# A change to a kernel

A Trainium2 kernel in raw Bass. Each change is traced through the code before it is run; then its result is given, and at the end why.

## The inputs

From the reference program:

~~~python
D_MODEL = 1024
BATCH = 1
SEQ = 512
DEPTH = 1
GRID_W = 64
N_HEADS = 8
HEAD_DIM = 64
ATTN_WIDTH = N_HEADS * HEAD_DIM
CONV_WIDTH = D_MODEL // 2
CONV_K = 3
WIN_ROWS_MAX = 8
WIN_COLS = 16
Q_COL_BLOCK = 16
KEY_COL_SPAN = 32
D_FF = 4 * D_MODEL
EPS = 1e-6
NEG_INF = -1e30
PROJ_SPLITS = [ATTN_WIDTH, ATTN_WIDTH, ATTN_WIDTH, CONV_WIDTH, CONV_WIDTH, CONV_WIDTH, D_MODEL]
PROJ_WIDTH = 3 * ATTN_WIDTH + 3 * CONV_WIDTH + 2 * D_MODEL
DEPTH_2 = 2
N_A_LAYERS = DEPTH_2 // 2
N_B_LAYERS = DEPTH_2 - N_A_LAYERS
D_FF_2 = 2816
RMS_EPS = 1e-6
RWKV_HEAD = 64
RWKV_HEADS = D_MODEL // RWKV_HEAD
DECAY_LORA = 64
AAA_LORA = 64
GATE_LORA = 128
GN_EPS = 64e-5
ATT_HEAD = 64
Q_HEADS = D_MODEL // ATT_HEAD
KV_HEADS = 4
GROUP = Q_HEADS // KV_HEADS
WINDOW = 128
BLOCK = 128
KV_WIDTH = KV_HEADS * ATT_HEAD
MASK_VALUE = -1e30
_drawn_inputs = setup_inputs
def setup_inputs(seed=0):
    out = dict(first_inputs(seed))
    for name, value in second_inputs(seed + 1).items():
        if name != "x":
            out[name + "_2"] = value
    return out
def setup_inputs(seed=0):
    import zlib
    import numpy as np
    out = dict(_drawn_inputs(seed))
    spreads = {}
    factors = {'q_norm_g': 8.0,
     'k_norm_g': 8.0,
     'rwkv_w1_2': 8.0,
     'rwkv_w2_2': 8.0,
     'rwkv_gn_b_2': 3.492,
     'attn_b_q_2': 8.0}
    for name, (base, spread) in spreads.items():
        noise = np.random.default_rng([zlib.crc32(name.encode()), seed]).standard_normal(out[name].shape)
        drawn = base * np.exp(spread * noise) if base else spread * noise
        out[name] = __import__('jax').numpy.asarray(drawn.astype(out[name].dtype))
    for name, factor in factors.items():
        out[name] = (out[name] * factor).astype(out[name].dtype)
    return out
~~~

## The kernel

This version passes the check below. Parts that the changes do not touch are left out, as marked.

~~~python
from contextlib import ExitStack
import numpy as np
from concourse import mybir
from concourse.alu_op_type import AluOpType as ALU
F32 = mybir.dt.float32
F32R = mybir.dt.float32r
ACT = mybir.ActivationFunctionType
AX_X = mybir.AxisListType.X
P = 128
T = 512
D = 1024
NT = D // P
SLAB = 2048
EPS = 1e-6
GN_EPS = 64e-5
# ... lines 16 to 31 left out
FIRST = {}
_n = 0
for _name, _k in _PARTS:
    FIRST[_name] = _n
    _n += _k
SLABS = _n
# ... lines 38 to 43 left out
    VEC[_name] = _v
    _v += _k
NVEC = _v
# ... lines 47 to 53 stand in the diff
NCST = _c0
def constants():
    c = np.zeros((P, NCST), np.float32)
# ... lines 57 to 62 left out
    for j in range(8):
        c[i, CST["sel"] + 16 * j + 2 * j + i // 64] = 1
    c[:, CST["mean"]] = 1 / D
    r, k = (i % 64)[:, None], np.arange(64)[None, :]
# ... lines 67 to 72 stand in the diff
        c[:, CST[f"lev{n}"]:CST[f"lev{n}"] + 64] = -(((r // s) % 2 == 1) & (k // s == r // s - 1)).astype(np.float32)
    return c
def spread_rows():
# ... lines 76 to 98 left out
def build(nc, x_in, stream, vec_in, cst_in, spread_in, restart_in, bias_in, mask_in, swa_in,
          x_out):
    ctx = ExitStack()
    with ctx:
# ... lines 103 to 111 left out
        work = sb("work", [P, 24, T])
        scratch = sb("scratch", [P, 4, T])
# ... lines 114 to 123 left out
        act_hi = nc.alloc_sbuf_tensor_at("act_hi", [P, NT, T], F32R, offset=base)
        act_lo = nc.alloc_sbuf_tensor_at("act_lo", [P, NT, T], F32R, offset=base + 8 * T * 4)
        hid_hi = nc.alloc_sbuf_tensor_at("hid_hi", [P, NT, T], F32R, offset=base + 16 * T * 4)
        hid_lo = nc.alloc_sbuf_tensor_at("hid_lo", [P, NT, T], F32R, offset=base + 24 * T * 4)
        ps = ctx.enter_context(nc.psum_tensor("ps", [P, 8, 512], F32))
        spill = nc.dram_tensor("spill", [8, P, NT, T], F32).ap()
        R_, K_, V_, LW_, A_, G_, Y_, BON_ = range(8)
        S = {n: sem(n) for n in (
# ... lines 132 to 136 left out
            "qk_sq", "qk_sum", "qk_mean", "qk_root", "qk_recip", "qk_bcast", "qk_done",
            "at_s", "at_max", "at_exp", "at_p", "at_pt", "at_ptsb", "at_vblk", "at_vt", "at_vtok", "at_o", "at_osb", "vtok_mm", "vtok_out",
            "t_made", "mix_made", "mix_hi", "mix_lo", "lora_mm", "lora_lo", "lora_out", "lora_g_out", "spilled",
# ... lines 140 to 147 stand in the diff
        def c(name, a=0, n=None, p0=0, p1=P):
            n = n if n is not None else {"ident": 128, "ones": 128, "blk64": 128, "blk1": 128, "sel": 16}.get(name, 64)
            return cst[p0:p1, CST[name] + a:CST[name] + a + n]
        def vec(name, k=0):
            return vecs[:, VEC[name] + k:VEC[name] + k + 1]
# ... lines 153 to 156 left out
        yflat = ybuf[:].rearrange("p k t -> p (k t)")
        def qk_squares(j):
            return area[:, (16 if j < 4 else 20) + j, :]
        spread, rows16, restart = yflat[:, 0:1024], yflat[0:16, 1024:1536], yflat[:, 1536:2048]
        rows16b = scratch[0:16, 2, :]
# ... lines 162 to 188 left out
        made = 0
# ... lines 190 to 192 left out
        AFTER_POST = {"ffn0_post": "lora", "mixer0_post": "ffn1_in0", "ffn1_post": "kv", "ffn2_post": "q2",
# ... lines 194 to 199 left out
        made = 0
# ... lines 201 to 210 left out
        STEPS = (16, 32)
        aflat = area[:].rearrange("p k t -> p (k t)")
        v_tiles = area[:, 24:32, :]
# ... lines 214 to 219 stand in the diff
        def in_a(m):
            return scratch[:, 3, :] if m % 2 == 0 else work[:, 21, :]
        def rw(name, m):
            if name in BY_TILE:
                return area[:, BY_TILE[name] + 8 * (m % 2), :]
            if name == "v":
                return area[:, 22 + m % 2, :]
            if name == "XT":
                return area[:, 6 + m % 2, :]
            if name[:2] == "LY":
                return work[:, 16 + int(name[2]), :]
            return area[:, SHARED[name], :]
        def before_turns(tile, level):
            return tile.rearrange("p (a b s) -> p a b s", b=2, s=2 << level)[:, :, 0, :]
        def after_turns(tile, level):
# ... lines 235 to 250 stand in the diff
        for n in range(5):
            NEEDS[f"LX{n}"] = (f"LY{n}", f"LT{n - 1}" if n else "KabT")
            NEEDS[f"LT{n}"] = (f"LY{n}", f"LT{n - 1}" if n else "KabT")
            if n:
                NEEDS[f"LY{n}"] = (f"LX{n - 1}",)
        JOB, OUT, BANK, BANK_BEFORE = {}, {}, {}, {}
# ... lines 257 to 273 stand in the diff
            k = work[64 * h:64 * h + 64, 4 + t // 4, :].rearrange("p (r c) -> p r c", c=64)
            return [k[:, :, NA_KEY0[t % 4]:NA_KEY0[t % 4] + 32]]
        def swa_q(t, h):
# ... lines 277 to 286 left out
        def _(sp):
            sp.dma_start(vecs[:], vec_in).then_inc(S["vecs_loaded"], 16)
            sp.dma_start(w_raw[:, 0, :], stream[0]).then_inc(raw_loaded[0], 16)
            sp.dma_start(x[:, 0:4, :], x_in[:, 0:4, :]).then_inc(S["x_loaded"], 16)
            sp.dma_start(x[:, 4:8, :], x_in[:, 4:8, :]).then_inc(S["x2_loaded"], 16)
            sp.dma_start(w_raw[:, 1, :], stream[1]).then_inc(raw_loaded[1], 16)
            sp.dma_start(cst[:], cst_in).then_inc(S["consts_loaded"], 16)
            sp.dma_start(work[:, 12:24, :], bias_in).then_inc(S["bias_loaded"], 16)
            sp.dma_start(area[:, 24:26, :].rearrange("p k t -> p (k t)")[:, 0:768], mask_in).then_inc(S["bias_loaded"], 16)
            def raw(begin, end):
                with sp.Fori(begin, end) as i:
# ... lines 298 to 303 stand in the diff
                sp.dma_start(IN_LW, spill[LW_][:, m]).then_inc(S["lw_loaded"], 16)
                if m >= 2:
                    sp.wait_ge(S["prep_done"], m - 1)
                sp.dma_start(in_a(m), spill[A_][:, m]).then_inc(S["a_loaded"], 16)
                sp.wait_ge(S["rk_made"], m)
                sp.dma_start(IN_K, spill[K_][:, m]).then_inc(S["k_loaded"], 16)
                sp.dma_start(IN_R, spill[R_][:, m]).then_inc(S["r_loaded"], 16)
                if m >= 2:
# ... lines 312 to 319 stand in the diff
            tt = nc.gpsimd.tensor_tensor
            def lo(n, s):
                pool.wait_ge(S["hi_made"], n + 1)
                tt(w_lo[:, s, :], w_raw[:, s, :], w_hi[:, s, :].bitcast(F32), ALU.subtract).then_inc(S["lo_made"], 1)
            def split(first, end):
# ... lines 325 to 330 left out
            def lo_by_halves(n, count):
                pool.wait_ge(S["hi_half"], count)
# ... lines 333 to 337 left out
            def rwkv_pool():
                pool.wait_ge(S["v_spilled"], 64)
                for m in range(1, NT):
# ... lines 341 to 347 left out
                    if m >= 2:
                        pool.wait_ge(S["dve_jobs"], OUT["Q", m - 2][1])
# ... lines 350 to 353 left out
                    tt(rw("dg", m).rearrange("p (n t) -> p n t", t=CH), c("eye").unsqueeze(1).broadcast_to([P, NCH, 64]),
                       grown[:, :, 64:65].broadcast_to([P, NCH, 64]), ALU.mult)
                    pool.wait_ge(S["dve_jobs"], OUT["spread", m][1])
                    tt(b, kkc, in_a(m), ALU.mult)
                    tt(rw("KK", m).rearrange("p (n t) -> p n t", t=CH), kkc.rearrange("p (n t) -> p n t", t=CH), grown[:, :, 0:64],
# ... lines 359 to 364 stand in the diff
                end = FIRST[AFTER_POST[name]] + 1 if name in AFTER_POST else SLABS - 1
# ... lines 366 to 372 stand in the diff
                    lo(end, 1)
                if name in WEIGHTS_EARLY:
                    lo_by_halves(end, WEIGHTS_EARLY[name] + 1)
                    done = end + 1
                for k in range(0, NT, 2) if name in PRE_AFTER else range(NT if name in AFTER_POST else 5):
                    pool.wait_ge(S["t_scaled"], T_BEFORE[name] + (k // 2 if name in PRE_AFTER else k) + 1)
                    tt(x[:, k, :], x[:, k, :], work[:, k, :], ALU.add).then_inc(S["x_made"], 1)
        @block.tensor
        def _(pe):
            mm = nc.tensor.matmul
            def slab_start(first, i, s):
                pe.wait_ge(S["lo_made"], i * 2 + (first + s + 1))
                if first or not isinstance(i, int):
                    pe.wait_ge(banks_free[s], i + first // 2)
            def slab(first, i, s, hi, lo, kt=8, middle=None, early=None, half=None):
                slab_start(first, i, s)
                for m in range(2):
                    for k in range(kt):
                        inst = product(s, m, k, hi, lo, k == kt - 1)
                        if m == 0 and k == 1 and early is not None:
                            early()
                    if m == 0 and half is not None:
                        inst.then_inc(half, 1)
# ... lines 396 to 406 stand in the diff
                with pe.Fori(begin, count // 2) as i:
                    for s in range(2):
                        slab(first, i, s, hi, lo, kt=kt)
            def eager_slab(first, hi, lo, kt, wait_tile):
                slab_start(first, 0, 0)
                for k in range(kt):
                    wait_tile(k)
                    for m in range(2):
                        inst = product(0, m, k, hi, lo, k == kt - 1)
                inst.then_inc(S["slab_mm"], 1)
# ... lines 417 to 420 left out
            def eager_out(key, first, kt):
                def pair_made(k):
# ... lines 423 to 425 left out
                    elif k % 2 == 0:
                        pe.wait_ge(banks_free[1], (first - kt) // 2 + k // 2 + 1)
                eager_slab(first, hid_hi, hid_lo, kt, pair_made)
            def pre_slabs(name, first, count, hi=act_hi, lo=act_lo):
                eager_slab(first, hi, lo, NT, lambda k: pe.wait_ge(S["ulo_made"], NT * SPLIT_NO[name] + k + 1))
                if name == "first":
                    pe.wait_ge(S["consts_loaded"], 16)
# ... lines 433 to 440 stand in the diff
                        else:
                            slab(first, i, s, hi, lo, kt=kt, half=S["half_mm"] if i + s == 2 else None)
                pe.wait_ge(S["sq_added"], NORM[name] + 1)
                sum_of(name, 0, True, False)
                sum_of(name, 1, False, False)
                pe.wait_ge(S["sq_made"], 4 * NORM[name] + 4)
                sum_of(name, 7, False, True).then_inc(S["sum_mm"], 1)
                stay_warm(1)
                spread_rms(name)
                stay_warm(4)
# ... lines 451 to 453 left out
            def wide_slab(first, s, hi, lo, k0):
                slab_start(first, 0, s)
                for m in range(4):
                    for k in range(4):
                        a = k * 512 + m * 128
                        wh, wl = w_hi[:, s, a:a + 128], w_lo[:, s, a:a + 128]
# ... lines 460 to 476 left out
            def ffn(f):
                for cn, kt in enumerate(FFN_CHUNKS):
# ... lines 479 to 488 left out
                    else:
                        post_slabs(f"ffn{f}_post", first + kt, hid_hi, hid_lo, kt=kt,
                                   eager=lambda: eager_out(key, first + kt, kt))
# ... lines 492 to 547 left out
                return inst
            def rwkv_job(kind, m):
                chunk = lambda tile, n: tile[:, 64 * n:64 * n + 64]
# ... lines 551 to 559 stand in the diff
                    half = out[:, 32 * n:32 * n + 32]
                    if kind[:2] == "LY":
                        inst = by_head(half, chunk(rw("KabT", m), n), before_turns(chunk(rw("X", m), n), int(kind[2])))
# ... lines 563 to 567 left out
                    elif kind == "y":
                        if n:
                            inst = by_head(chunk(out, n), state_of(n), chunk(rw("Q", m), n))
# ... lines 571 to 587 stand in the diff
                    if kind == "KabT":
                        pe.wait_ge(S["prep_done"], m + 1)
                    if kind == "vT":
                        pe.wait_ge(S["v_loaded"], 16 * (m + 1))
# ... lines 592 to 600 stand in the diff
                for m in range(NT):
                    pe.wait_ge(S["kk_sq"], m + 1)
                    inst = mm(ps[0:16, 7, :], c("sel", 16 * m), work[:, m, :], start=(m == 0), stop=(m == NT - 1))
# ... lines 604 to 612 left out
            def qk_spread(j):
                if j >= 4:
                    pe.wait_ge(S["qk_done"], j - 3)
                mm(ps[:, 4 + j % 4, :], spread[0:16, 128 * j:128 * j + 128], rows16, start=True, stop=True).then_inc(S["qk_bcast"], 1)
# ... lines 617 to 657 left out
            for j, (col, hi, lo) in enumerate(((0, act_hi, act_lo), (0, hid_hi, hid_lo), (128, act_hi, act_lo))):
                for k in range(NT):
                    pe.wait_ge(S["mix_lo"], NT * j + k + 1)
                    a = k * 256 + col
                    wh, wl = w_hi[:, 0, a:a + 128], w_lo[:, 0, a:a + 128]
# ... lines 663 to 668 left out
            for j in range(24):
# ... lines 670 to 675 left out
                wh, wl = w_hi[:, 1, a:a + 128], w_lo[:, 1, a:a + 128]
# ... lines 677 to 680 left out
                inst.then_inc(S["lora_mm"] if j < 23 else S["slab_mm"], 1)
            pe.wait_ge(S["banks1_free"], FIRST["r"] // 2)
            for name, j, hi, lo in (("r", 3, act_hi, act_lo), ("k", 4, hid_hi, hid_lo), ("v", 5, act_hi, act_lo)):
                eager_slab(FIRST[name], hi, lo, NT, lambda k: pe.wait_ge(S["mix_lo"], NT * j + k + 1))
                slab(FIRST[name], 0, 1, hi, lo, middle=kk_sums if name == "v" else None)
                if name != "v":
                    slabs(FIRST[name], 4, hi, lo, begin=1)
            slab(FIRST["v"], 1, 0, act_hi, act_lo)
            slab(FIRST["v"], 1, 1, act_hi, act_lo, middle=lambda: rwkv_pe(0, 1))
# ... lines 690 to 713 stand in the diff
            pre_slabs("mixer1_pre", FIRST["q2"], 4)
            for b in range(4):
                for a in range(2):
# ... lines 717 to 722 left out
            post_slabs("mixer1_post", FIRST["o2"], act_hi, act_lo,
                       eager=lambda: eager_slab(FIRST["o2"], act_hi, act_lo, NT, lambda k: pe.wait_ge(S["branch_made"], k + 2)))
            ffn(3)
        @block.scalar
        def _(act):
            af = nc.scalar.activation
            def hi_next(first, i, s):
                act.wait_ge(raw_loaded[1 - s], (i + (first // 2 + s + 1 if s else first // 2 + 1)) * 16)
                if first + s or not isinstance(i, int):
                    act.wait_ge(S["slab_mm"], i * 2 + (first + s))
                nc.scalar.copy(w_hi[:, 1 - s, :], w_raw[:, 1 - s, :]).then_inc(S["hi_made"], 1)
            def slabs(first, count, body=None, head=None):
# ... lines 735 to 742 left out
                begin = 1 if head is not None else 0
                end = first + count == SLABS
# ... lines 745 to 769 left out
            def pre(name, free, x_ready):
                act.wait_ge(S["slab_mm"], free)
                for k in range(NT):
                    x_ready(k)
                    dst = hid_hi if name == "kv" else act_hi
                    af(dst[:, k, :], x[:, k, :], ACT.Copy, scale=vec(GAIN[name], k)).then_inc(S["uhi_made"], 1)
                    if k % 2:
                        square_of_x(name, k // 2)
            def second_hi():
                for k in range(NT):
                    af(act_hi[:, k, :], x[:, k, :], ACT.Copy, scale=vec(GAIN["ffn2_pre"], k)).then_inc(S["uhi2_made"], 1)
# ... lines 781 to 786 left out
                return ready
            def x_after_slabs(first):
                return lambda k: act.wait_ge(banks_free[k // 2 % 2], first // 2 + k // 4 + 1)
# ... lines 790 to 798 stand in the diff
                    af(pairs(squares(name))[:, n], pairs(ybuf)[:, n], ACT.Square).then_inc(S["sq_made"], 1)
                if first + 4 < SLABS:
                    hi_next(first, 1, 1)
                preload(ACT.Sqrt)
                act.wait_ge(S["half_out"], POST_NO[name] + 1)
                af(squares(name)[:, 6, :], ybuf[:, 6, 0:T], ACT.Square).then_inc(S["half_sq"], 1)
                n = first + 5
                if name in WEIGHTS_EARLY:
                    act.wait_ge(raw_loaded[1], (n // 2 + 1) * 16)
                    act.wait_ge(S["slab_mm"], n - 1)
                    nc.scalar.copy(w_hi[:, 1, 0:1024], w_raw[:, 1, 0:1024]).then_inc(S["hi_half"], 1)
                act.wait_ge(banks_free[1], first // 2 + 2)
                af(squares(name)[:, 7, :], ybuf[:, 7, 0:T], ACT.Square).then_inc(S["sq_made"], 1)
                if name in WEIGHTS_EARLY:
                    nc.scalar.copy(w_hi[:, 1, 1024:2048], w_raw[:, 1, 1024:2048]).then_inc(S["hi_made"], 1)
                root(name)
# ... lines 815 to 840 left out
            def attention(a):
                g0, steps = 16 * a, STEPS[a]
                for t in range(steps + 3):
# ... lines 844 to 850 left out
                    if t < steps:
                        g, b, e = g0 + t, t % 3, t % 2
                        act.wait_ge(S["at_max"], g + 1)
                        for h in range(2):
                            inst = af(p_buf[:, b, h, :], p_buf[:, b, h, :], ACT.Exp,
                                      bias=small[:, 12 + 2 * e + h:13 + 2 * e + h],
                                      accum_out=small[:, 16 + 2 * e + h:17 + 2 * e + h])
                        if a == 1:
                            for h in range(2):
                                inst = af(small[:, 24 + 2 * e + h:25 + 2 * e + h],
                                          sinks[:, 2 * (t // 4) + h:2 * (t // 4) + h + 1], ACT.Exp,
                                          bias=small[:, 12 + 2 * e + h:13 + 2 * e + h])
# ... lines 863 to 895 left out
            def rwkv_act():
# ... lines 897 to 937 left out
                for n in range(4):
# ... lines 939 to 943 left out
                    if n == 1:
                        act.wait_ge(S["spilled"], 80)
                        act.wait_ge(S["mix_lo"], 6 * NT)
                        act.dma_start(IN_LW, spill[LW_][:, 0]).then_inc(S["lw_loaded"], 16)
                        act.dma_start(in_a(0), spill[A_][:, 0]).then_inc(S["a_loaded"], 16)
                        act.dma_start(IN_K, spill[K_][:, 0]).then_inc(S["k_loaded"], 16)
                        act.dma_start(IN_R, spill[R_][:, 0]).then_inc(S["r_loaded"], 16)
                        act.wait_ge(S["v_spilled"], 16)
                        act.dma_start(rw("v", 0), spill[V_][:, 0]).then_inc(S["v_loaded"], 16)
                        act.wait_ge(S["kk_max"], 1)
                        af(rows16, rows16, ACT.Sqrt).then_inc(S["kk_root"], 1)
# ... lines 955 to 957 left out
                    act.wait_ge(S["slab_mm"], FIRST["v"] + n + 1)
                    nc.scalar.copy(pairs(v_tiles)[:, n], banks(2 * s)).then_inc(banks_free[s], 1)
                    act.wait_ge(banks_free[s], FIRST["v"] // 2 + i + 1)
# ... lines 961 to 981 stand in the diff
                    act.wait_ge(S["prep_done"], m)
                af(kkc, IN_K, ACT.Copy, scale=vec("k_k", m)).then_inc(S["kkc_made"], 1)
                act.wait_ge(S["a_loaded"], 16 * (m + 1))
                af(rw("K", m), in_a(m), ACT.Identity, scale=vec("k_a", m), bias=oma[:, m:m + 1]).then_inc(S["at_made"], 1)
            def decays(m):
                act.wait_ge(S["cum_made"], m + 1)
                af(grown[:, :, 1:65], cum.rearrange("p (n t) -> p n t", t=CH), ACT.Exp, scale=-DECAY).then_inc(S["grown_made"], 1)
                act.wait_ge(S["grown_made"], m + 1)
                af(cum, cum, ACT.Exp, scale=DECAY).then_inc(S["inv_made"], 1)
            def rwkv_act_jobs():
                for kind, m in ORDER:
                    if kind == "LY0":
                        act.wait_ge(S["job_mm"], JOB[kind, m])
                        af(rk_sums, c("blk1"), ACT.Copy, scale=vec("r_k", m)).then_inc(S["rkw_made"], 1)
                        if m + 1 < NT:
# ... lines 997 to 1002 stand in the diff
                    p = ps[:, BANK[kind, m], :]
                    if kind == "U":
                        inst = af(rw("U", m), p, ACT.Copy, scale=-1.0)
# ... lines 1006 to 1013 left out
            nc.scalar.copy(w_hi[:, 0, :], w_raw[:, 0, :]).then_inc(S["hi_made"], 1)
            for k in range(NT):
                if k % 4 == 0:
                    act.wait_ge(S["x2_loaded"] if k else S["x_loaded"], 16)
                af(act_hi[:, k, :], x[:, k, :], ACT.Copy, scale=vec(GAIN["first"], k)).then_inc(S["uhi_made"], 1)
# ... lines 1019 to 1091 left out
        def _(dve):
            tt = nc.vector.tensor_tensor
            stt = nc.vector.scalar_tensor_tensor
            ts = nc.vector.tensor_scalar
            copy = nc.vector.tensor_copy
# ... lines 1097 to 1120 left out
            def lo_of_x(name, k):
                dve.wait_ge(S["uhi_made"], NT * SPLIT_NO[name] + k + 1)
                hi, lo = (hid_hi, hid_lo) if name == "kv" else (act_hi, act_lo)
# ... lines 1124 to 1142 left out
            def post_slabs(name, first, body):
                for n in range(3):
                    dve.wait_ge(S["slab_mm"], first + n + 1)
                    body(slice(2 * n, 2 * n + 2), banks(2 * (n % 2))).then_inc(banks_free[n % 2], 1)
                    if n == 2:
                        add_squares(name, 1)
                dve.wait_ge(S["half_mm"], POST_NO[name] + 1)
                body(slice(6, 7), banks(2, 1)).then_inc(S["half_out"], 1)
                add_squares(name, 2)
                dve.drain()
                dve.wait_ge(S["half_sq"], POST_NO[name] + 1)
                sq = squares(name)
                tt(sq[:, 0, :], sq[:, 0, :], sq[:, 6, :], ALU.add).then_inc(S["sq_added"], 1)
                dve.wait_ge(S["slab_mm"], first + 4)
                body(slice(7, 8), banks(3, 1)).then_inc(banks_free[1], 1)
# ... lines 1158 to 1239 left out
            def rwkv_dve():
# ... lines 1241 to 1251 left out
                for j in range(6):
                    hi, lo = (hid_hi, hid_lo) if j in (1, 4) else (act_hi, act_lo)
# ... lines 1254 to 1264 left out
                    for k in range(NT + 1):
                        e = NT * j + k
                        if k < NT:
# ... lines 1268 to 1271 left out
                            stt(out=scratch[:, 2 + k % 2, :], in0=ybuf[:, k, 0:T], scalar=vec(f"mu{MIX[j]}", k), in1=scratch[:, k % 2, :],
                                op0=ALU.mult, op1=ALU.add).then_inc(S["mix_made"], 1)
                        if k:
                            dve.wait_ge(S["mix_hi"], e)
                            dve.wait_ge(S["mix_made"], e)
                            tt(lo[:, k - 1, :], scratch[:, 2 + (k - 1) % 2, :], hi[:, k - 1, :].bitcast(F32), ALU.subtract).then_inc(S["mix_lo"], 1)
                dve.wait_ge(S["slab_mm"], FIRST["v"])
# ... lines 1279 to 1284 left out
                ts(rows16, ps[0:16, 7, :], 1e-24, None, ALU.max).then_inc(S["kk_max"], 1)
                dve.wait_ge(S["kk_root"], 1)
# ... lines 1287 to 1313 stand in the diff
                return tile.rearrange("p (n t) -> p n t", t=CH)
            def mask(name):
                return c(name).unsqueeze(1).broadcast_to([P, NCH, 64])
            def scan(m):
                dve.wait_ge(S["lw_loaded"], 16 * (m + 1))
                if m:
                    dve.wait_ge(S["prep_done"], m)
                nc.vector.tensor_tensor_scan(cum, restart, IN_LW, 0.0, ALU.mult, ALU.add).then_inc(S["cum_made"], 1)
            def products_0():
# ... lines 1323 to 1333 left out
                dve.wait_ge(S["job_mm"], JOB["spread", 0])
                tt(kkc, kkc, ps[:, BANK["spread", 0], :], ALU.mult).then_inc(S["dve_jobs"], 1)
                dve.drain()
                tt(b, kkc, in_a(0), ALU.mult)
                tt(chunks(rw("KK", 0)), chunks(kkc), grown[:, :, 0:64], ALU.mult)
                dve.drain()
                tt(b, b, cum, ALU.mult).then_inc(S["prep_done"], 1)
# ... lines 1341 to 1349 stand in the diff
                        inst.then_inc(S["dve_jobs"], 1)
                        continue
# ... lines 1352 to 1358 stand in the diff
                        tt(chunks(rw("KabT", m)), chunks(p), mask("strict"), ALU.mult)
                        dve.drain()
                        inst = tt(chunks(rw("XT", m)), chunks(rw("XT", m)), mask("eye"), ALU.add)
# ... lines 1362 to 1542 left out
def stream_of(a):
    out = np.zeros((SLABS, P, SLAB), np.float32)
    def put(name, w, width=256, tiles=None):
        kt = w.shape[0] // P
# ... lines 1547 to 1590 left out
def kernel(**inputs):
# ... lines 1592 to 1596 left out
    bias = np.stack([rpb[:, rel_r, rel_c[:, n, :]] for n in range(3)], 2).transpose(1, 0, 2, 3)
# ... lines 1598 to 1612 left out
~~~

## The check

Each version is built for the chip and then run in the instruction-level simulator with its race detector on. The run must end, and the outputs must be finite and agree with the reference within bounds. A version can fail by a data race, a semaphore race, a deadlock, NaN or inf, wrong values, a read of memory that it has not written, or a refusal by the build. The simulator fills memory that was never written with NaN and refuses most reads of bytes that still belong to an earlier tile. The race detector takes semaphore waits and drains, with what follows from them, as order. Queue order serves between TensorE's matmuls and transposes, except in the row-tile case below; on another engine it does not order a compute instruction's write after an earlier compute instruction's read, whatever the distance. It also counts as data races, when nothing orders them, two engines on one PSUM bank and 32-partition quadrant, reads included; two matmuls from different row tiles of one tiling mode into one bank and quadrant; and two Pool instructions in which different Q7 cores both read or both write the same 16 partitions, the cores being counted from each operand's start partition. A wait on an engine's compute instruction covers its earlier compute instructions. Most reads of SBUF or PSUM bytes last written under another tensor's name are refused, padding included.

## Change 1, to the kernel above

~~~diff
--- before.py
+++ after.py
@@ -47,7 +47,7 @@
 CST = {}
 _c0 = 0
 for _name, _k in [("ident", 128), ("ones", 128), ("blk64", 128), ("blk1", 128), ("sel", 128), ("mean", 1),
-                  ("strict", 64), ("incl", 64), ("eye", 64), ("firstT", 64), ("first", 64),
+                  ("strict", 64), ("incl", 64), ("eye", 64), ("cen", 64), ("firstT", 64), ("first", 64),
                   ("lev0", 64), ("lev1", 64), ("lev2", 64), ("lev3", 64), ("lev4", 64), ("sinks", 16)]:
     CST[_name] = _c0
     _c0 += _k
@@ -67,6 +67,7 @@
     c[:, CST["strict"]:CST["strict"] + 64] = r < k
     c[:, CST["incl"]:CST["incl"] + 64] = r <= k
     c[:, CST["eye"]:CST["eye"] + 64] = r == k
+    c[:, CST["cen"]:CST["cen"] + 64] = (r == k) - 1 / 64
     c[:, CST["firstT"]:CST["firstT"] + 64] = -((k % 2 == 1) & (r == k - 1)).astype(np.float32)
     c[:, CST["first"]:CST["first"] + 64] = -((r % 2 == 1) & (k == r - 1)).astype(np.float32)
     for n, s in enumerate((2, 4, 8, 16, 32)):
@@ -140,8 +141,7 @@
             "v_spilled", "lw_loaded", "a_loaded", "r_loaded", "k_loaded", "v_loaded", "kk_sq", "kk_sum", "kk_max", "kk_root", "kk_recip",
             "cum_made", "kkc_made", "at_made", "grown_made", "inv_made", "rkw_made", "rk_made", "prep_done",
             "job_mm", "dve_jobs", "act_jobs", "pe_waited",
-            "gn_loaded", "gn_mean", "gn_d", "gn_sq", "gn_sum", "gn_var", "gn_root", "gn_recip", "gn_bcast", "gn_scaled", "gn_affine",
-            "gn_gated", "gn_hi", "gn_lo",
+            "g_loaded", "gn_sq", "gn_root", "gn_affine", "gn_recip", "gn_gated", "gn_hi", "gn_lo",
         )}
         raw_loaded = (S["raw0_loaded"], S["raw1_loaded"])
         banks_free = (S["banks0_free"], S["banks1_free"])
@@ -214,6 +214,10 @@
         IN_LW, IN_K, IN_R = scratch[:, 0, :], scratch[:, 1, :], scratch[:, 2, :]
         cum, grown = yflat[:, 2048:2560], yflat[:, 2560:3080].rearrange("p (n t) -> p n t", t=65)
         kkc, rk_sums = yflat[:, 3080:3592], yflat[:, 3592:3720]
+        gn_var, gn_root, gn_rstd = yflat[:, 3720:3728], yflat[:, 3728:3736], yflat[:, 3736:3744]
+        gn_square = work[:, 23, :]
+        def gate(m):
+            return work[:, 22 if m < NT - 1 else 21, :]
         BY_TILE = {"R": 16, "KK": 17, "b": 18, "K": 19, "rk": 20, "dg": 21}
         SHARED = {"KabT": 0, "KakT": 1, "Kv": 2, "RkT": 3, "RbT": 4, "X": 5, "kT": 8, "bT": 9, "vT": 10, "KKT": 11,
                   "W": 12, "U": 13, "M": 14, "Q": 15, "C": 30, "S": 31}
@@ -235,16 +239,23 @@
             return tile.rearrange("p (a b s) -> p a b s", b=2, s=2 << level)[:, :, 1, :]
         def state_of(n):
             return rw("C", 0)[:, 0:64] if n == 1 else rw("S", 0)[:, 64 * n:64 * n + 64]
-        ROUND = [("W", -1), ("U", -1), ("LY0", 0), ("M", -1), ("C", -1), ("LX0", 0), ("LT0", 0), ("S1", -1), ("Q", -1), ("kT", 0),
-                 ("LY1", 0), ("S2", -1), ("Yo", -1), ("KakT", 0), ("LX1", 0), ("LT1", 0), ("S3", -1), ("bT", 0), ("RkT", 0),
-                 ("LY2", 0), ("S4", -1), ("vT", 0), ("RbT", 0), ("spread", 1), ("LX2", 0), ("LT2", 0), ("S5", -1), ("KKT", 0),
-                 ("LY3", 0), ("S6", -1), ("Kv", 0), ("LX3", 0), ("LT3", 0), ("y", -1), ("bonus", 0), ("LY4", 0),
-                 ("KabT", 1), ("X", 1), ("LT4", 0)]
+        ROUND = [("W", -1), ("U", -1), ("LY0", 0), ("gs", -2), ("M", -1), ("C", -1), ("LX0", 0), ("LT0", 0), ("gq", -2), ("S1", -1),
+                 ("Q", -1), ("kT", 0), ("LY1", 0), ("S2", -1), ("gr", -2), ("Yo", -1), ("KakT", 0), ("LX1", 0), ("LT1", 0), ("S3", -1),
+                 ("gx", -2), ("bT", 0), ("RkT", 0), ("LY2", 0), ("S4", -1), ("vT", 0), ("RbT", 0), ("spread", 1), ("LX2", 0), ("LT2", 0),
+                 ("S5", -1), ("KKT", 0), ("LY3", 0), ("S6", -1), ("Kv", 0), ("LX3", 0), ("LT3", 0), ("y", -1), ("LY4", 0),
+                 ("KabT", 1), ("LT4", 0), ("bonus", 0), ("X", 1)]
+        LAST = [("W", 7), ("U", 7), ("split", 1), ("gs", 6), ("out", 1), ("M", 7), ("C", 7), ("gq", 6), ("split", 2), ("out", 2), ("S1", 7),
+                ("Q", 7), ("split", 3), ("gr", 6), ("S2", 7), ("Yo", 7), ("S3", 7), ("gx", 6), ("out", 3), ("S4", 7), ("split", 4),
+                ("out", 4), ("S5", 7), ("split", 0), ("out", 0), ("S6", 7), ("split", 5), ("out", 5), ("y", 7), ("split", 6), ("out", 6),
+                ("gs", 7), ("gq", 7), ("gr", 7), ("gx", 7), ("split", 7)]
+        SPLITS = [tile for kind, tile in LAST if kind == "split"]
         ORDER = [("spread", 0), ("KabT", 0), ("X", 0)]
-        for m in range(NT + 1):
+        for m in range(NT):
             ORDER += [(kind, m + late) for kind, late in ROUND if 0 <= m + late < NT]
+        ORDER += LAST
+        NO_JOB = ("gq", "gr", "split", "out")
         BY_ACT = ("kT", "bT", "vT", "KKT", "Kv", "W", "U", "C", "Yo")
-        NEEDS = {"W": ("LT4", "KKT"), "U": ("LT4", "Kv"), "M": ("W", "bT"), "C": ("U", "kT", "vT", "bT"), "Q": ("W", "RbT"),
+        NEEDS = {"W": ("LT4", "KKT"), "U": ("LT4", "Kv"), "M": ("W", "bT"), "C": ("U", "kT", "vT", "bT"), "Q": ("W", "RbT"), "gs": ("y",),
                  "Yo": ("U", "vT", "RkT", "RbT"), "Kv": ("KakT", "vT"), "S1": ("M", "C"), "y": ("S6", "Q"), "LY0": ("KabT", "X")}
         for n in range(2, 7):
             NEEDS[f"S{n}"] = (f"S{n - 1}",)
@@ -257,17 +268,28 @@
         counts = {"dve_jobs": 0, "act_jobs": 0}
         in_bank = {}
         turn = 4
-        for n, job in enumerate(ORDER):
+        jobs = 0
+        last_turn = False
+        for job in ORDER:
+            if job == LAST[0]:
+                last_turn = True
+            if job[0] in NO_JOB:
+                continue
             engine = "act_jobs" if job[0] in BY_ACT else "dve_jobs"
             counts[engine] += 1
-            JOB[job], OUT[job] = n + 1, (engine, counts[engine])
-            if job[0][0] == "S":
+            jobs += 1
+            JOB[job], OUT[job] = jobs, (engine, counts[engine])
+            if job[0][0] == "S" or job[0] == "gs":
                 continue
-            BANK[job] = turn % 7
+            if last_turn:
+                BANK[job] = 2 + turn % 5 if job[0] != "gx" else 4 + job[1] % 2
+            else:
+                BANK[job] = turn % 7
             turn += 1
             if BANK[job] in in_bank:
                 BANK_BEFORE[job] = in_bank[BANK[job]]
             in_bank[BANK[job]] = job
+        LAST_IN_BANK = dict(in_bank)
         def na_q(t, h):
             return work[64 * h:64 * h + 64, t // 4, 128 * (t % 4):128 * (t % 4) + 128]
         def na_k(t, h):
@@ -298,6 +320,10 @@
                     for s in range(2):
                         sp.wait_ge(S["lo_made"], i * 2 + (s - 1))
                         sp.dma_start(w_raw[:, s, :], stream[i * 2 + s]).then_inc(raw_loaded[s], 16)
+            def load_gate(m):
+                if 1 <= m < NT - 1:
+                    sp.wait_ge(S["gn_gated"], m)
+                sp.dma_start(gate(m), spill[G_][:, m]).then_inc(S["g_loaded"], 16)
             raw(1, FIRST["rwkv_o"] // 2 + 1)
             for m in range(1, NT):
                 sp.wait_ge(S["cum_made"], m)
@@ -312,8 +338,11 @@
                     sp.wait_ge(S["dve_jobs"], OUT["bonus", m - 2][1])
                 sp.wait_ge(S["v_spilled"], 64)
                 sp.dma_start(rw("v", m), spill[V_][:, m]).then_inc(S["v_loaded"], 16)
-            sp.wait_ge(S["dve_jobs"], OUT["LT4", NT - 1][1])
-            sp.dma_start(work[:, 16:24, :], spill[G_]).then_inc(S["gn_loaded"], 16)
+                if m >= 2:
+                    load_gate(m - 2)
+            load_gate(NT - 2)
+            sp.wait_ge(S["prep_done"], NT)
+            load_gate(NT - 1)
             raw(FIRST["rwkv_o"] // 2 + 1, SLABS // 2)
         @block.gpsimd
         def _(pool):
@@ -359,6 +388,18 @@
                        ALU.mult)
                     pool.drain()
                     tt(b, b, cum, ALU.mult).then_inc(S["prep_done"], 1)
+                    if m >= 3:
+                        gated(m - 3)
+                gated(NT - 3)
+                lo(FIRST["rwkv_o"] + 1, 1)
+                gated(NT - 2)
+            def gated(m):
+                pool.wait_ge(S["gn_affine"], m + 1)
+                pool.wait_ge(S["dve_jobs"], OUT["gx", m][1])
+                pool.wait_ge(S["g_loaded"], 16 * (m + 1))
+                tt(work[:, m, :], work[:, m, :], work[:, 8 + m, :], ALU.add)
+                pool.drain()
+                tt(work[:, m, :], work[:, m, :], gate(m), ALU.mult).then_inc(S["gn_gated"], 1)
             lo(0, 0)
             done = 1
             for name, n in POST_NO.items():
@@ -366,7 +407,7 @@
                 if name == "mixer0_post":
                     split(done, FIRST["rwkv_o"] + 1)
                     rwkv_pool()
-                    done = FIRST["rwkv_o"] + 1
+                    done = FIRST["rwkv_o"] + 2
                 split(done, end)
                 done = end
                 if name not in AFTER_POST:
@@ -396,11 +437,11 @@
                     if m == 0 and middle is not None:
                         middle()
                 inst.then_inc(S["slab_mm"], 1)
-            def product(s, m, k, hi, lo, end):
+            def product(s, m, k, hi, lo, end, begin=None):
                 a = k * 256 + m * 128
                 wh, wl = w_hi[:, s, a:a + 128], w_lo[:, s, a:a + 128]
                 out = ps[:, 2 * s + m, :]
-                mm(out, wh, hi[:, k, :], start=(k == 0), stop=False)
+                mm(out, wh, hi[:, k, :], start=(k == 0) if begin is None else begin, stop=False)
                 mm(out, wh, lo[:, k, :], start=False, stop=False)
                 return mm(out, wl, hi[:, k, :], start=False, stop=end)
             def slabs(first, count, hi, lo, kt=8, begin=0):
@@ -433,8 +474,8 @@
                 slab(first, 0, 1, hi, lo, early=lambda: sums(name), middle=lambda: spread_rms(name))
                 if count > 2:
                     slabs(first, count, hi, lo, begin=1)
-            def post_slabs(name, first, hi, lo, kt=8, eager=None):
-                for i in range(2):
+            def post_slabs(name, first, hi, lo, kt=8, eager=None, begin=0):
+                for i in range(begin, 2):
                     for s in range(2):
                         if eager is not None and i + s == 0:
                             eager()
@@ -551,9 +592,20 @@
                 if kind[0] == "S":
                     n = int(kind[1])
                     return by_head(ps[:, 7, 64 * (n % 2):64 * (n % 2) + 64], chunk(rw("M", m), n), state_of(n))
+                if kind == "gs":
+                    heads = c("blk64").rearrange("p (h k) -> p h k", h=2)[:, :, 0]
+                    for t in range(4):
+                        inst = mm(ps[:, 7, 128 + 2 * t:130 + 2 * t], gn_square[:, 128 * t:128 * t + 128], heads, start=True, stop=True)
+                    return inst
                 out = ps[:, BANK[kind, m], :]
                 if kind == "spread":
                     return mm(out, spread[0:16, 128 * m:128 * m + 128], rows16, start=True, stop=True)
+                if kind == "gx":
+                    for t in range(4):
+                        for h in range(2):
+                            inst = mm(out[64 * h:64 * h + 64, 128 * t:128 * t + 128],
+                                      gn_rstd[:, 2 * t + h:2 * t + h + 1].broadcast_to([P, 64]), c("ident"), start=True, stop=True)
+                    return inst
                 if kind == "bonus":
                     return mm(out, rk_sums, rw("rk", m), start=True, stop=True)
                 for n in range(NCH):
@@ -571,17 +623,33 @@
                     else:
                         names = PRODUCTS[kind]
                         for i in range(0, len(names), 2):
-                            rhs = c("eye") if names[i + 1] is None else chunk(rw(names[i + 1], m), n)
+                            rhs = c("cen") if names[i + 1] is None else chunk(rw(names[i + 1], m), n)
                             inst = by_head(chunk(out, n), chunk(rw(names[i], m), n), rhs, start=(i == 0), stop=(i + 2 == len(names)))
+                return inst
+            def out_products(s, k, begin=False, end=False):
+                pe.wait_ge(S["gn_lo"], SPLITS.index(k) + 1)
+                for m in range(2):
+                    inst = product(s, m, k, hid_hi, hid_lo, end, begin)
                 return inst
             def rwkv_pe(begin, end):
                 seen = {}
-                def made(kind, m):
-                    name, count = OUT[kind, m]
+                def made(name, count):
                     if seen.get(name, 0) < count:
                         pe.wait_ge(S[name], count)
                         seen[name] = count
                 for kind, m in ORDER[begin:end]:
+                    if kind == "out":
+                        if m == SPLITS[0]:
+                            slab_start(FIRST["rwkv_o"], 0, 0)
+                            for b in range(2):
+                                made(*OUT[LAST_IN_BANK[b]])
+                        out_products(0, m, m == SPLITS[0])
+                    if kind in NO_JOB:
+                        continue
+                    if kind == "gs":
+                        pe.wait_ge(S["gn_sq"], m + 1)
+                    if kind == "gx":
+                        pe.wait_ge(S["gn_recip"], m + 1)
                     if kind == "spread":
                         pe.wait_ge(S["kk_recip"], 1)
                         pe.wait_ge(S["kkc_made"], m + 1)
@@ -592,9 +660,9 @@
                     if kind == "bonus":
                         pe.wait_ge(S["rkw_made"], m + 1)
                     for need in NEEDS.get(kind, ()):
-                        made(need, m)
+                        made(*OUT[need, m])
                     if (kind, m) in BANK_BEFORE:
-                        made(*BANK_BEFORE[kind, m])
+                        made(*OUT[BANK_BEFORE[kind, m]])
                     waited()
                     rwkv_job(kind, m).then_inc(S["job_mm"], 1)
             def kk_sums():
@@ -690,24 +758,19 @@
             rwkv_pe(1, 3)
             pe.wait_ge(banks_free[0], FIRST["rwkv_o"] // 2)
             pe.wait_ge(banks_free[1], FIRST["rwkv_o"] // 2)
-            rwkv_pe(3, len(ORDER))
-            for m in range(NT):
-                pe.wait_ge(S["dve_jobs"], OUT["y", NT - 1][1])
-                if m >= 2:
-                    pe.wait_ge(S["gn_d"], m - 1)
-                mm(ps[:, 4 + m % 2, :], c("blk64"), work[:, m, :], start=True, stop=True).then_inc(S["gn_mean"], 1)
-                if m:
-                    pe.wait_ge(S["gn_sq"], m)
-                    mm(ps[0:16, 6, :], c("sel", 16 * (m - 1)), scratch[:, (m - 1) % 2, :], start=(m == 1), stop=False).then_inc(S["gn_sum"], 1)
-            pe.wait_ge(S["gn_sq"], NT)
-            mm(ps[0:16, 6, :], c("sel", 16 * 7), scratch[:, 1, :], start=False, stop=True).then_inc(S["gn_sum"], 1)
-            pe.wait_ge(S["gn_recip"], 1)
-            for m in range(NT):
-                if m >= 2:
-                    pe.wait_ge(S["gn_scaled"], m - 1)
-                mm(ps[:, 4 + m % 2, :], spread[0:16, 128 * m:128 * m + 128], rows16, start=True, stop=True).then_inc(S["gn_bcast"], 1)
-            post_slabs("mixer0_post", FIRST["rwkv_o"], act_hi, act_lo,
-                       eager=lambda: eager_slab(FIRST["rwkv_o"], act_hi, act_lo, NT, lambda k: pe.wait_ge(S["gn_lo"], k + 1)))
+            rwkv_pe(3, ORDER.index(("gx", NT - 1)))
+            slab_start(FIRST["rwkv_o"], 0, 1)
+            for b in (2, 3):
+                engine, count = OUT[LAST_IN_BANK[b]]
+                pe.wait_ge(S[engine], count)
+            for k in SPLITS[:3]:
+                out_products(1, k, k == SPLITS[0])
+            rwkv_pe(ORDER.index(("gx", NT - 1)), len(ORDER))
+            for k in SPLITS[3:7]:
+                out_products(1, k)
+            out_products(0, 7, end=True).then_inc(S["slab_mm"], 1)
+            out_products(1, 7, end=True).then_inc(S["slab_mm"], 1)
+            post_slabs("mixer0_post", FIRST["rwkv_o"], hid_hi, hid_lo, begin=1)
             ffn(1)
             pre_slabs("kv", FIRST["kv"], 2, hid_hi, hid_lo)
             ffn(2)
@@ -790,9 +853,10 @@
             def hid_half(key, i, s, pair=None):
                 act.wait_ge(S["prod_made"], i + (PAIR_STEPS[key] + 1) if pair is None else i * 2 + (PAIR_STEPS[key] + s + 1))
                 nc.scalar.copy(pairs(hid_hi)[:, i if pair is None else pair], banks(2 * s)).then_inc(S["hid_hi_made"], 1)
-            def post_slabs(name, first, head=None):
+            def post_slabs(name, first, head=None, second=True):
                 for n in range(3):
-                    hi_next(first, n // 2, n % 2)
+                    if n or second:
+                        hi_next(first, n // 2, n % 2)
                     if n == 0 and head is not None:
                         head()
                     act.wait_ge(banks_free[n % 2], first // 2 + n // 2 + 1)
@@ -961,21 +1025,7 @@
                     act.dma_start(pairs(spill[V_])[:, n], pairs(v_tiles)[:, n]).then_inc(S["v_spilled"], 16)
                 act.wait_ge(S["v_spilled"], 64)
                 rwkv_act_jobs()
-                for m in range(NT):
-                    act.wait_ge(S["gn_d"], m + 1)
-                    if m >= 2:
-                        act.wait_ge(S["gn_sum"], m - 1)
-                    af(scratch[:, m % 2, :], work[:, m, :], ACT.Square).then_inc(S["gn_sq"], 1)
-                act.wait_ge(S["gn_var"], 1)
-                af(rows16b, rows16, ACT.Sqrt).then_inc(S["gn_root"], 1)
-                for m in range(NT + 1):
-                    if m < NT:
-                        act.wait_ge(S["gn_scaled"], m + 1)
-                        af(work[:, m, :], work[:, m, :], ACT.Identity, scale=vec("gn_g", m), bias=vec("gn_b", m)).then_inc(S["gn_affine"], 1)
-                    if m:
-                        act.wait_ge(S["gn_gated"], m)
-                        nc.scalar.copy(act_hi[:, m - 1, :], work[:, m - 1, :]).then_inc(S["gn_hi"], 1)
-                post_slabs("mixer0_post", FIRST["rwkv_o"])
+                post_slabs("mixer0_post", FIRST["rwkv_o"], second=False)
             def keys(m):
                 act.wait_ge(S["k_loaded"], 16 * (m + 1))
                 if m:
@@ -997,6 +1047,24 @@
                             keys(m + 1)
                     if kind == "LX0" and m + 1 < NT:
                         decays(m + 1)
+                    if kind == "LY0" and m + 1 == NT:
+                        hi_next(FIRST["rwkv_o"], 0, 0)
+                    if kind == "gs":
+                        act.wait_ge(S["dve_jobs"], OUT["y", m][1])
+                        if m:
+                            act.wait_ge(S["job_mm"], JOB["gs", m - 1])
+                        af(gn_square, work[:, m, :], ACT.Square).then_inc(S["gn_sq"], 1)
+                    if kind == "gq":
+                        act.wait_ge(S["dve_jobs"], OUT["gs", m][1])
+                        if m:
+                            act.wait_ge(S["gn_recip"], m)
+                        af(gn_root, gn_var, ACT.Sqrt).then_inc(S["gn_root"], 1)
+                        act.wait_ge(S["dve_jobs"], OUT["bonus", m][1])
+                        af(work[:, 8 + m, :], work[:, 8 + m, :], ACT.Identity, bias=vec("gn_b", m)).then_inc(S["gn_affine"], 1)
+                    if kind == "split":
+                        act.wait_ge(S["gn_gated"], m + 1)
+                        act.wait_ge(S["job_mm"], JOB["LT4", NT - 1])
+                        nc.scalar.copy(hid_hi[:, m, :], work[:, m, :]).then_inc(S["gn_hi"], 1)
                     if kind not in BY_ACT:
                         continue
                     act.wait_ge(S["job_mm"], JOB[kind, m])
@@ -1287,27 +1355,6 @@
                 nc.vector.reciprocal(rows16, rows16).then_inc(S["kk_recip"], 1)
                 products_0()
                 rwkv_dve_jobs()
-                for m in range(NT):
-                    dve.wait_ge(S["gn_mean"], m + 1)
-                    tt(work[:, m, :], work[:, m, :], ps[:, 4 + m % 2, :], ALU.subtract).then_inc(S["gn_d"], 1)
-                dve.wait_ge(S["gn_sum"], NT)
-                ts(rows16, ps[0:16, 6, :], 1 / 64, GN_EPS, ALU.mult, ALU.add).then_inc(S["gn_var"], 1)
-                dve.wait_ge(S["gn_root"], 1)
-                nc.vector.reciprocal(rows16, rows16b).then_inc(S["gn_recip"], 1)
-                for m in range(NT + 1):
-                    if m < NT:
-                        dve.wait_ge(S["gn_bcast"], m + 1)
-                        tt(work[:, m, :], work[:, m, :], ps[:, 4 + m % 2, :], ALU.mult).then_inc(S["gn_scaled"], 1)
-                    if m:
-                        w = work[:, m - 1, :]
-                        dve.wait_ge(S["gn_affine"], m)
-                        tt(w, w, work[:, 8 + m - 1, :], ALU.add)
-                        dve.drain()
-                        if m == 1:
-                            dve.wait_ge(S["gn_loaded"], 16)
-                        tt(w, w, work[:, 16 + m - 1, :], ALU.mult).then_inc(S["gn_gated"], 1)
-                        dve.wait_ge(S["gn_hi"], m)
-                        tt(act_lo[:, m - 1, :], w, act_hi[:, m - 1, :].bitcast(F32), ALU.subtract).then_inc(S["gn_lo"], 1)
                 post_slabs("mixer0_post", FIRST["rwkv_o"], lambda at, p: copy(ybuf[:, at, 0:T], p))
                 post("mixer0_post", 1.0)
             def chunks(tile):
@@ -1341,9 +1388,25 @@
             def rwkv_dve_jobs():
                 dve.wait_ge(S["v_spilled"], 64)
                 for kind, m in ORDER[1:]:
-                    if kind in BY_ACT:
+                    if kind in BY_ACT or kind in ("gq", "out"):
+                        continue
+                    if kind == "gr":
+                        dve.wait_ge(S["gn_root"], m + 1)
+                        if m:
+                            dve.wait_ge(S["job_mm"], JOB["gx", m - 1])
+                        nc.vector.reciprocal(gn_rstd, gn_root).then_inc(S["gn_recip"], 1)
+                        continue
+                    if kind == "split":
+                        dve.wait_ge(S["job_mm"], JOB["y" if m > 5 else "Q" if m == 0 else "LT4", NT - 1])
+                        dve.wait_ge(S["gn_hi"], SPLITS.index(m) + 1)
+                        tt(hid_lo[:, m, :], work[:, m, :], hid_hi[:, m, :].bitcast(F32), ALU.subtract).then_inc(S["gn_lo"], 1)
                         continue
                     dve.wait_ge(S["job_mm"], JOB[kind, m])
+                    if kind == "gs":
+                        if m:
+                            dve.wait_ge(S["gn_root"], m)
+                        ts(gn_var, ps[:, 7, 128:136], GN_EPS, None, ALU.add).then_inc(S["dve_jobs"], 1)
+                        continue
                     if kind[0] == "S" and kind != "spread":
                         n = int(kind[1])
                         inst = tt(state_of(n + 1), ps[:, 7, 64 * (n % 2):64 * (n % 2) + 64], rw("C", m)[:, 64 * n:64 * n + 64], ALU.add)
@@ -1352,7 +1415,17 @@
                     p = ps[:, BANK[kind, m], :]
                     level = int(kind[2]) if kind[0] == "L" else None
                     half = p[:, 0:256].rearrange("p (a s) -> p a s", s=2 << level) if kind[0] == "L" else None
-                    if kind == "spread":
+                    if kind == "gx":
+                        w = work[:, m, :]
+                        inst = stt(out=w, in0=w, scalar=vec("gn_g", m), in1=p, op0=ALU.mult, op1=ALU.mult)
+                        if m == NT - 1:
+                            dve.drain()
+                            dve.wait_ge(S["gn_affine"], NT)
+                            tt(w, w, work[:, 8 + m, :], ALU.add)
+                            dve.drain()
+                            dve.wait_ge(S["g_loaded"], 16 * NT)
+                            tt(w, w, gate(m), ALU.mult).then_inc(S["gn_gated"], 1)
+                    elif kind == "spread":
                         inst = tt(kkc, kkc, p, ALU.mult)
                     elif kind == "KabT":
                         tt(chunks(rw("XT", m)), chunks(p), mask("firstT"), ALU.mult)
~~~

### Trace

1. Hunks in order.
- `CST`/`constants`: new `cen` block, 64 columns, `(r == k) - 1/64`.
- Semaphores: the old `gn_*` set is replaced by `g_loaded, gn_sq, gn_root, gn_affine, gn_recip, gn_gated, gn_hi, gn_lo`.
- New views: `gn_var/gn_root/gn_rstd` in `yflat` 3720..3744, `gn_square` = work 23, `gate` = work 22 or 21.
- `ROUND`, `LAST`, `ORDER`, `NEEDS`: jobs `gs, gq, gr, gx, split, out`.
- Bank plan: last-turn banks 2..6, `gx` in 4/5, `gs` in bank 7 columns 128..135.
- SP: `load_gate` per tile. Pool: `gated`, and an early `lo` of slab rwkv_o+1.
- PE: `product(begin=)`, `gs`, `gx`, `out_products`, `eye` to `cen`, post_slabs from i=1. The mean and broadcast matmuls go.
- ACT: square, root, affine and split. DVE: variance, reciprocal, scaling and low split. The operand moves from act_hi/lo to hid_hi/lo.

2. `yflat` bytes. `rk_sums` ends at 3720; the new views take 3720..3744, which overlap no printed view. `gn_var` is written by DVE before ACT's `Sqrt` (wait on OUT gs), `gn_root` before `reciprocal` (wait on gn_root), and `gn_rstd` before PE (wait on gn_recip). Reuse: the `gn_var` write waits gn_root m, `gn_root` waits gn_recip m, and `gn_rstd` waits job gx m-1. All three cycles close.

3. Do `gs` and the S jobs collide in bank 7? PE writes `gs` m only after `("gs": ("y",))`, and y needs S6, so DVE's last S read is finished. S1 then needs M and C; M is a DVE job after gs on that queue, so its count covers the `ts(gn_var, ps[:, 7, 128:136]...)` read. In LAST, gs 7 follows y 7. Closed.

4. `gx` shape: `gn_rstd[:, 2t+h]` broadcast to [P, 64] as stationary operand, identity moving. Output row i, column j is rstd[j], on partitions 64h..64h+63: the wanted broadcast. `stt` takes one tensor from PSUM and one from SBUF, which is legal. For `gs`, `blk64` columns 0 and 64 average the squares of the two heads; that block also formed the removed mean, so its 1/64 is present.

5. Banks in LAST. `2 + turn % 5` keeps new jobs out of banks 0 and 1; the first `out` waits OUT of LAST_IN_BANK 0 and 1. Before slab half s=1 there are waits for the occupants of banks 2 and 3, and only gx 7 (bank 5) and gs 7 (bank 7) remain. Banks 0..3 each hold one accumulation group with start at k=SPLITS[0]=1 and stop at k=7. Tiles 1,2,3,4,0,5,6,7 are each added once in both halves.

6. Overwrites by the split. hid_hi tile m lies at area 16+m, hid_lo at 24+m. Tile 0 low covers R of m=7 (area 24), guarded by JOB Q 7; DVE's own Q read is covered by later S waits. Tile 4 low covers rk of m=7 (area 28), read by bonus 7, which now follows LT4. The LT4 wait alone would not cover it, but DVE has already waited for S4, a later PE job. Tiles 6 and 7 low cover C and S and wait for y 7. Ordered.

7. Gate loads. Load 0 is issued at m=2 and load m for 1..6 waits gn_gated m, so tile 22 has been read. Load 7 goes to work 21 after prep_done 8, when in_a(7) has been consumed. Loads 6 and 7 can both be in flight on `g_loaded`, and `gated(6)` waits 112. Can load 7 fill that count? The Trainium skill's DMA page says completion is not FIFO per issuing engine, so on silicon it can. On SP's side, printed unchanged code has the same form: a(m) is issued after prep_done m-1 with no printed wait of SP on a(m-1), and v(m) likewise. That does not make it safe; it leaves the hazard possible, not certain.

8. Progress. Pool's gated(0) at m=3 needs gx 0, in PE round 2; spread 3, awaited earlier, is in that round too. `lo(FIRST["rwkv_o"] + 1, 1)` needs `hi_next` at LY0 7, which ACT reaches without Pool's later work. The 8th `gn_gated` comes from DVE after split 6, so ACT's wait for 7 is met by Pool only. No cycle appears.

9. Mean removal. The old code subtracted a blk64 mean from y. Now `gs` squares y directly, so y must already be centred over its 64 value rows. The one new source is `rhs = c("cen") if names[i + 1] is None`. For vT this is right: v transposed times (I - 1/64) centres each time row over value, and Kv, U, C and Yo inherit it. The bonus keeps raw v.

10. Which other jobs take a None operand? The line has no test on `kind`. kT and bT may use `dg`, which carries end-of-chunk decay. KKT is KK transposed, [time, key]; KK is already scaled by `grown[:, :, 0:64]`, so a plain transpose needs a plain identity. The printed branches are S, gs, spread, gx, bonus, the L jobs, y and the PRODUCTS branch; nothing printed gives KKT another path. `PRODUCTS` and lines 563 to 567 are left out, so this is inferred from the needed algebra.

11. Follow KKT for m=0, chunk 0. With `cen`, every time row of KKT loses its mean over 64 keys. W = LT4 with KKT is then centred over key, so M = dg minus a W/bT term and Q = R minus a W/RbT term are altered. KakT and KabT use KK itself and stay uncentred, so nothing compensates. The state of chunks 2..7 and y move by an amount of order the key mean. All values remain finite.

12. Operand move. `post_slabs` now reads hid_hi/lo while `squares("mixer0_post")` is written; its location is left out, so no claim is made.

13. Weighing. Banks, slots and waits close. The shared `g_loaded` is possible only by schedule. The unconditional `cen` applies on every schedule and most likely centres KKT's key axis, so finite wrong outputs are forecast, with the hidden product table as the main doubt.

Verdict before the run: it gives wrong values (chance of passing: 42 in 100).

### Result

The version failed with a semaphore race.

~~~text
SemaphoreRace: Pool (I-404) waits for semaphore $200 g_loaded >= 112, which can be met by SP (I-169) (incremented it to 112) and also by SP (I-171) (incremented it to 128): on hardware the wait may pass after either.
~~~

## Trying a fix

Step 7 found this fault. `gated(6)` on Pool waits for `g_loaded` at 112; load 6 is I-169 and load 7, I-171, reaches 128. SP holds load 7 only on `prep_done`. It must follow load 6's increment, so SP should wait for 112 first.

~~~diff
--- before.py
+++ after.py
@@ -343,4 +343,5 @@
             load_gate(NT - 2)
             sp.wait_ge(S["prep_done"], NT)
+            sp.wait_ge(S["g_loaded"], 16 * (NT - 1))
             load_gate(NT - 1)
             raw(FIRST["rwkv_o"] // 2 + 1, SLABS // 2)
~~~

Load 7 now starts after all of load 6's increments, so nothing later can supply the 112 of `gated(6)`. Loads 1 to 6 already follow the preceding gate's use through `gn_gated`. Load 6 finishes without anything from load 7, so the new wait adds no cycle. What the race may have hidden is `cen` reaching KKT through the left-out product table, or the left-out square tiles meeting the operand's new home in `hid_hi` and `hid_lo`. Chance of passing: 70 in 100.

The patched version passed the check.

The run confirms that the wait on `g_loaded` removes the race; the patched version was not run on a chip. It cures the fault and gives up the overlap of loads 6 and 7. "SP holds load 7 only on `prep_done`" is false: load 6's wait for `gn_gated` comes first. "It must follow load 6's increment" is too strong: following Pool's wait also serves. The forecast's `cen` and square-tile risks were guesses at left-out lines; neither showed.

## Why change 1 failed

For a wait for at least a count, an uncounted increment is safe when it is ordered after the wait or after the increments that the wait counted. The check's message reports a wait that breaks this rule, and the Trainium skill's page "DMA: Bandwidth & Descriptors" describes the hazard: with two DMAs in flight on one semaphore, early engine completions of the later fill the count of the earlier. Before the change one DMA brought all gates on `gn_loaded`, so its wait had no second increment to confuse. On a chip Pool could multiply by stale partitions of `work[:, 22, :]`.

The trace in hindsight. Step 7 found the pair and the threshold, then called it "possible, not certain"; step 13 ranked it below `cen` as "possible only by schedule". The race check asks whether different increments can meet a wait, so possibility suffices. Pool posts the eighth `prep_done` before `gated(NT - 3)`, whose `gn_gated` load 6 awaits. Load 7's own wait is therefore already met when load 6 is issued.

Step 7 also called the loads on `a_loaded` and `v_loaded` the same form. It passed over SP's printed wait for `cum_made` m ahead of them, and lines of Pool, ACT and DVE that could order those loads are left out. The passing run reports no race there.

Step 5 said that `gs` 7 remains when slab half s=1 begins. That is false: `LAST` puts `gs` 7 before `gx` 7, so `rwkv_pe(3, ORDER.index(("gx", NT - 1)))` has already issued it, and only `gx` 7 remains of the PE jobs. The banks stay apart either way.

Steps 10 and 11 moved from an unprinted table to a centred KKT, and step 13 called this unconditional. The patched version keeps `rhs = c("cen") if names[i + 1] is None` and agrees with the reference within bounds, so that second fault did not exist in a form that the check sees. A hazard visible in printed lines should have outranked a guess about hidden ones.

To carry over. When a change makes several DMAs increment one semaphore, check for each wait below the final count whether every increment that it does not count is ordered after that wait or after the increments that the wait counts; an increment so ordered is safe. A gate on another semaphore that is already met does not separate them.
